# A change to a kernel

A Trainium2 kernel in raw Bass. Each change is traced through the code before it is run; then its result is given, and at the end why.

## The inputs

From the reference program:

~~~python
D_MODEL = 2048
BATCH = 1
SEQ = 512
DEPTH = 2
PLE_DIM = 256
HEAD_DIM = 128
NSA_HEADS = D_MODEL // 256
NSA_KV_GROUPS = 2
NSA_HPG = NSA_HEADS // NSA_KV_GROUPS
NSA_WIDTH = NSA_HEADS * HEAD_DIM
KV_W = NSA_KV_GROUPS * HEAD_DIM
CMP_LEN = 32
CMP_STRIDE = 16
SEL_BLOCK = 64
SEL_TOPK = 16
WINDOW = 512
Q_BLOCK = 128
HG_HEADS = D_MODEL // 256
HG_DK = 128
HG_DV = 128
HG_WIDTH = HG_HEADS * HG_DV
HG_CHUNK = 64
CONV_CH = D_MODEL
CONV_K = 31
N_EVEN = (DEPTH + 1) // 2
N_ODD = DEPTH // 2
DEEPNORM_ALPHA = (2.0 * DEPTH) ** 0.25
DEEPNORM_BETA = (8.0 * DEPTH) ** -0.25
LN_EPS = 1e-5
EVEN_SPLITS = (NSA_WIDTH, KV_W, KV_W, KV_W, KV_W, KV_W, KV_W, NSA_HEADS * 3, NSA_WIDTH,
               HG_HEADS * HG_DK, HG_HEADS * HG_DK, HG_WIDTH, HG_WIDTH)
EVEN_IN = sum(EVEN_SPLITS)
kernel_name = "hybrid_nsa_hgrn2_conformer_deepnorm"
_drawn_inputs = setup_inputs
def setup_inputs(seed: int = 0) -> dict:
    key = jax.random.key(seed)
    ks = jax.random.split(key, 24)
    def nrm(k, shape, scale):
        return jax.random.normal(k, shape, jnp.float32) * scale
    cw = CMP_LEN * HEAD_DIM
    return {
        'x': nrm(ks[0], (BATCH, SEQ, D_MODEL), 1.0),
        'p': nrm(ks[1], (DEPTH, BATCH, SEQ, PLE_DIM), 1.0),
        'ev_w_in': nrm(ks[2], (N_EVEN, D_MODEL, EVEN_IN), D_MODEL ** -0.5),
        'ev_cmp_pe_k': nrm(ks[3], (N_EVEN, CMP_LEN, HEAD_DIM), 0.1),
        'ev_cmp_w1_k': nrm(ks[4], (N_EVEN, cw, HEAD_DIM), cw ** -0.5),
        'ev_cmp_w2_k': nrm(ks[5], (N_EVEN, HEAD_DIM, HEAD_DIM), HEAD_DIM ** -0.5),
        'ev_cmp_pe_v': nrm(ks[6], (N_EVEN, CMP_LEN, HEAD_DIM), 0.1),
        'ev_cmp_w1_v': nrm(ks[7], (N_EVEN, cw, HEAD_DIM), cw ** -0.5),
        'ev_cmp_w2_v': nrm(ks[8], (N_EVEN, HEAD_DIM, HEAD_DIM), HEAD_DIM ** -0.5),
        'ev_hg_norm': 1.0 + nrm(ks[9], (N_EVEN, HG_WIDTH), 0.1),
        'hgrn_lb': nrm(ks[10], (N_EVEN, HG_HEADS * HG_DK), 1.0),
        'ev_w_out': nrm(ks[11], (N_EVEN, NSA_WIDTH + HG_WIDTH, D_MODEL),
                        (NSA_WIDTH + HG_WIDTH) ** -0.5 * DEEPNORM_BETA),
        'od_w_in': nrm(ks[12], (N_ODD, D_MODEL, 3 * CONV_CH), D_MODEL ** -0.5),
        'od_conv_w': nrm(ks[13], (N_ODD, CONV_K, CONV_CH), CONV_K ** -0.5),
        'od_conv_b': nrm(ks[14], (N_ODD, CONV_CH), 0.02),
        'od_ln_g': 1.0 + nrm(ks[15], (N_ODD, CONV_CH), 0.1),
        'od_ln_b': nrm(ks[16], (N_ODD, CONV_CH), 0.02),
        'od_w_out': nrm(ks[17], (N_ODD, CONV_CH, D_MODEL), CONV_CH ** -0.5 * DEEPNORM_BETA),
        'post_ln_g': 1.0 + nrm(ks[18], (DEPTH, D_MODEL), 0.1),
        'post_ln_b': nrm(ks[19], (DEPTH, D_MODEL), 0.02),
        'ple_w': nrm(ks[20], (DEPTH, PLE_DIM, D_MODEL), PLE_DIM ** -0.5),
        'ple_gate_w': nrm(ks[21], (DEPTH, D_MODEL, D_MODEL), D_MODEL ** -0.5),
    }
def setup_inputs(seed=0):
    import zlib
    import numpy as np
    out = dict(_drawn_inputs(seed))
    spreads = {}
    factors = {'ev_cmp_pe_k': 8.0,
     'ev_cmp_w1_k': 8.0,
     'ev_cmp_w2_k': 8.0,
     'ev_cmp_pe_v': 8.0,
     'ev_hg_norm': 4.736,
     'od_conv_b': 8.0,
     'od_ln_g': 3.973,
     'od_ln_b': 24.696}
    for name, (base, spread) in spreads.items():
        noise = np.random.default_rng([zlib.crc32(name.encode()), seed]).standard_normal(out[name].shape)
        drawn = base * np.exp(spread * noise) if base else spread * noise
        out[name] = __import__('jax').numpy.asarray(drawn.astype(out[name].dtype))
    for name, factor in factors.items():
        out[name] = (out[name] * factor).astype(out[name].dtype)
    return out
~~~

## The kernel

This version passes the check below. Parts that the changes do not touch are left out, as marked.

~~~python
import numpy as np
from contextlib import ExitStack
import concourse.bass as bass
from concourse import mybir
P = 128
T = 512
D = 2048
KC = D // P
NT = T // P
HEADS = 8
GROUPS = 2
HPG = HEADS // GROUPS
CMP_LEN, CMP_STRIDE = 32, 16
NCMP = T // CMP_STRIDE - 1
CONV_K = 31
PLE_K = 2
ALPHA = (2.0 * 2) ** 0.25
EPS = 1e-5
C_FIRST = 6
WARM_UP = 14
LAG = 6
NEG = -1e30
LN_FLOOR = 2.0 ** -63
W_KV = 0
W_HEAD = 13
W_PLE = ((61, 78), (143, 160))
W_OUT = (62, 144)
W_GATE = (79, 161)
W_CONV = 95
W_TILES = 177
G_PLE = ((61, 85), (157, 181))
G_OUT = (69, 165)
G_GATE = (93, 189)
G_CONV = 109
HALVES = (64, 32, 16, 8, 4, 2, 1)
LEVELS = 8
HALF = P // 2
MASKS = P + len(HALVES) * HALF
C_LNG = 0
C_LNB = C_LNG + 32
C_CG = C_LNB + 32
C_CB = C_CG + KC
C_CBIAS = C_CB + KC
C_CW = C_CBIAS + KC
C_NORM = C_CW + KC * CONV_K
C_LBRAW = C_NORM + HEADS
C_PE = C_LBRAW + HEADS
C_SLOPE = C_PE + 2 * CMP_LEN
C_SEEN = C_SLOPE + HEADS
C_ID = C_SEEN + 1
C_DIST = C_ID + P
C_DISTC = C_DIST + T
C_TILE = C_DISTC + NT * NCMP
NPAR = C_TILE + NT
# ... lines 55 to 61 left out
    tt = np.arange(NT)[None, :, None] * P + t[:, :, None]
# ... lines 63 to 72 left out
LN_COUNTS = dict(
# ... lines 74 to 76 left out
    def __init__(self, base, mul=0, var=0):
        self.base, self.mul, self.var = base, mul, var
    def n(self, off=0):
        return self.var * self.mul + (self.base + off) if self.mul else self.base + off
    def half(self, off=0):
        return self.var * (self.mul // 2) + (self.base // 2 + off) if self.mul else self.base // 2 + off
    def plus(self, k):
        return Idx(self.base + k, self.mul, self.var)
    @property
    def slot(self):
        return self.base % 2
def wait(eng, sem, value):
    if not isinstance(value, int) or value > 0:
        eng.wait_ge(sem, value)
def build(nc, xT, wall, w1, w2, pT, par_in, masks_in, out):
    F = mybir.dt.float32
    R = mybir.dt.float32r
    U8 = mybir.dt.uint8
    ALU = mybir.AluOpType
    ACT = mybir.ActivationFunctionType
    ds = bass.ds
    x2_dram = nc.dram_tensor("x2_residual", [P, KC * T], F).ap()
    with ExitStack() as ctx:
        def sb(name, shape, dt=F):
            return ctx.enter_context(nc.sbuf_tensor(name, shape, dt))
        sems = {}
        def S(name):
            if name not in sems:
                sems[name] = ctx.enter_context(nc.semaphore(name))
            return sems[name]
# ... lines 107 to 111 left out
        Y = sb("Y", [P, KC * T])
        Z = sb("Z", [P, KC * T])
        tmp = sb("tmp", [P, 2688])
        par = sb("par", [P, NPAR])
        msk = sb("msk", [P, MASKS], U8)
        ones = sb("ones", [P, P])
        p_hi = sb("p_hi", [P, PLE_K, T], R)
        p_lo = sb("p_lo", [P, PLE_K, T], R)
        bias = sb("bias", [P, T + NT * NCMP])
# ... lines 121 to 129 left out
        lb = sb("lb", [P, 4, HEADS])
        ident = par[:, C_ID:C_ID + P]
        def pcol(c, j):
            return par[:, ds(j + c, 1)] if not isinstance(j, int) else par[:, c + j:c + j + 1]
        def chunk(buf, j):
            return buf[:, ds(j * T, T)] if not isinstance(j, int) else buf[:, j * T:(j + 1) * T]
        ksT, kwT, vs, vw = [[Z[:, (2 * n + g) * T:(2 * n + g + 1) * T] for g in range(GROUPS)] for n in range(4)]
        ZU = 8 * T
# ... lines 138 to 156 left out
        AT = tmp[:, 4 * T:5 * T]
# ... lines 158 to 161 left out
        p_raw0 = vT2 = tmp[:, 0:2 * T]
# ... lines 163 to 171 left out
        UW = T + CONV_K - 1
        U = [tmp[:, n * UW:(n + 1) * UW] for n in range(2)]
# ... lines 174 to 178 left out
        POFF = (0, 128, 384, 768)
        TOFF = (0, 512, 1024, 896)
        def prob_of(ti):
            return prob[:, POFF[ti]:POFF[ti] + (ti + 1) * P]
        def pb(name):
            return ctx.enter_context(nc.psum_tensor(name, [P, T], F))
        G = [pb("G0"), pb("G1")]
        X = [pb("X0"), pb("X1"), pb("X2")]
        TB = [pb("T0"), pb("T1"), pb("T2")]
        O = X[0]
        LEVEL_AT = ((X[1], 0), (X[2], 0), (X[2], 256), (TB[2], 0), (X[0], 0), (X[0], 256), (X[1], 0), (X[1], 256))
        LEVEL_BANK_DONE = (1, 3, 3, 4, 6, 6, 8, 8)
        SCORES = ((3, X[0], 0), (2, X[1], 0), (0, X[1], 3 * P), (1, X[2], 0))
        def drained(g):
            return S(f"bank_free{g.slot}"), g.half(1)
        def frees(ins, g):
            ins.then_inc(S(f"bank_free{g.slot}"), 1)
        def landed(w):
            return S(f"w_landed{w.slot}"), w.half(1) * 16
        def after(name, n, steps):
            return S(name), steps + LN_COUNTS[name] * n
        def quarter(q):
            return slice(q * D // 4, (q + 1) * D // 4)
        def quarter_landed(n, q):
            return f"w_landed{n}" if q == 3 else f"w{n}_landed_{q}"
        def head_tile(h, k):
            return Idx(W_HEAD + 6 * h + k) if isinstance(h, int) else Idx(W_HEAD + k, 6, h)
        def before(w):
            return Idx(w.base - 6, w.mul, w.var)
# ... lines 208 to 223 left out
        def _(pool):
            pool.wait_ge(S("w_landed1"), 16)
            pool.dma_start(par[:, :], par_in).then_inc(S("par_landed"), 16)
            pool.dma_start(p_raw0, pT[0]).then_inc(S("p0_landed"), 16)
            pool.dma_start(w1_sb[0], w1[0]).then_inc(S("w1k_landed"), 16)
            pool.dma_start(w1_sb[1], w1[1]).then_inc(S("w1v_landed"), 16)
            pool.dma_start(w2_sb, w2).then_inc(S("w2_landed"), 16)
            pool.wait_ge(S("p_split"), 1)
            pool.dma_start(p_raw0[:, 0:MASKS], masks_in).then_inc(S("msk_landed"), 16)
            def residual(layer):
                for n in range(4):
                    pool.wait_ge(S(f"act_split{layer}"), 4 * (n + 1))
                    src = (xT, x2_dram)[layer][:, n * 4 * T:(n + 1) * 4 * T]
                    pool.dma_start(Y[:, n * 4 * T:(n + 1) * 4 * T], src).then_inc(S(f"res_landed{layer}_{n}"), 16)
            def x1_low(layer):
                for j in range(KC):
                    pool.wait_ge(S(f"x1_hi{layer}"), j + 1)
                    pool.tensor_tensor(a_lo[:, j, :], chunk(Y, j), a_hi[:, j, :].bitcast(F), ALU.subtract).then_inc(
                        S(f"x1_split{layer}"), 1)
            def store(layer):
                dst = (x2_dram, out)[layer]
                with pool.Fori(0, KC) as j:
                    pool.wait_ge(S(f"x_out{layer}"), j + 1)
                    pool.dma_start(chunk(dst, j), chunk(Y, j)).then_inc(S(f"stored{layer}"), 16)
# ... lines 248 to 252 left out
            def split(k, i=0):
                w = Idx(W_CONV + k, 0 if isinstance(i, int) else 10, i)
                pool.wait_ge(S("w_hi"), w.n(1))
                pool.wait_ge(S("w_split"), w.n())
                pool.tensor_tensor(w_lo[:, w.slot, :], w_raw[:, w.slot, :], w_hi[:, w.slot, :].bitcast(F),
                                   ALU.subtract).then_inc(S("w_split"), 1)
            def passed():
                pool.sem_inc(S("pool_passed"), 1)
            def sum_c(j):
                pool.wait_ge(S("conv_done"), j + 2)
                pool.wait_ge(S("first_summed"), j + 1)
                passed()
                pool.tensor_tensor(ln_sum, ln_sum, chunk(Y, j), ALU.add).then_inc(S("first_summed"), 1)
            def centre_c(c):
                pool.wait_ge(S("conv_done"), c + 2)
                passed()
                pool.tensor_tensor(chunk(Y, c), chunk(Y, c), c_shift, ALU.subtract).then_inc(S("centred"), 1)
                pool.wait_ge(*after("centred", 1, c + 1))
                pool.wait_ge(*after("c_summed", 1, c))
                passed()
                pool.tensor_tensor(ln_sum, ln_sum, chunk(Y, c), ALU.add).then_inc(S("c_summed"), 1)
                pool.wait_ge(*after("squared", 1, c + 1))
                pool.wait_ge(*after("sq_summed", 1, c))
                pool.tensor_tensor(c_sqs, c_sqs, c_sq[0], ALU.add).then_inc(S("sq_summed"), 1)
# ... lines 277 to 302 left out
        def _(pe):
            def mm(o, l, r, start=True, stop=True):
                return pe.matmul(o, l, r, start=start, stop=stop)
            def gemm(w, g, acts=None):
                pe.wait_ge(S("w_split"), w.n(1))
                wait(pe, S(f"bank_free{g.slot}"), g.half())
                o = G[g.slot][:, :]
                for k in range(KC):
                    if acts:
                        pe.wait_ge(S(acts), k + 1)
                    hi, lo = w_hi[:, w.slot, k * P:(k + 1) * P], w_lo[:, w.slot, k * P:(k + 1) * P]
                    mm(o, hi, a_hi[:, k, :], k == 0, False)
                    mm(o, hi, a_lo[:, k, :], False, False)
                    last = mm(o, lo, a_hi[:, k, :], False, k == KC - 1)
                last.then_inc(S("gemm_done"), 1)
# ... lines 318 to 339 left out
            def gemms(w, g, n):
                with pe.Fori(0, n // 2) as i:
                    for k in range(2):
                        gemm(Idx(w + k, 2, i), Idx(g + k, 2, i))
# ... lines 344 to 388 left out
            def scores(g, keys, cmp_too, sem):
                for ti, bank, at in SCORES:
                    n = (ti + 1) * P
                    last = mm(bank[:, at:at + n], qT[:, ti * P:(ti + 1) * P], keys[g][:, 0:n])
                if cmp_too:
                    for ti in range(NT):
                        last = mm(X[2][:, 256 + 32 * ti:256 + 32 * ti + NCMP], qT[:, ti * P:(ti + 1) * P],
                                  kcT[:, g * NCMP:(g + 1) * NCMP])
                last.then_inc(S(sem), 1)
            def turn_probs(cmp_too, sem):
                if cmp_too:
                    pe.transpose(TB[2][:, 256:384], probc, ident)
                for ti in range(NT):
                    for mj in range(ti + 1):
                        at = TOFF[mj] + (ti - mj) * P
                        last = pe.transpose(TB[at // T][:, at % T:at % T + P], prob_of(ti)[:, mj * P:(mj + 1) * P], ident)
                last.then_inc(S(sem), 1)
            def values(v, g, start, stop):
                for mj in range(NT):
                    n = T - mj * P
                    last = mm(O[:, mj * P:T], v[g][:, mj * P:(mj + 1) * P], probT[:, TOFF[mj]:TOFF[mj] + n],
                              start and mj == 0, stop and mj == NT - 1)
                return last
# ... lines 412 to 429 left out
            def state_sums(h):
                pe.wait_ge(S("kp_ready"), h)
                pe.wait_ge(S("vi_ready"), h)
                for c in range(NT - 1):
                    at = slice(c * P, (c + 1) * P)
                    last = mm(TB[2][:, at], kp[:, at], vi[:, at])
                last.then_inc(S("sums_done"), 1)
            def hgrn_out(h):
                pe.wait_ge(S("level_copied"), h * LEVELS)
                pe.wait_ge(S("state_ready"), h)
                for c in range(NT):
                    at = slice(c * P, (c + 1) * P)
                    last = mm(TB[0][:, at], vi[:, at], AT[:, at], True, c == 0)
                    if c:
                        last = mm(TB[0][:, at], state[:, (c - 1) * P:c * P], qg[:, at], False, True)
                last.then_inc(S("o_done"), 1)
            def head(h, g, first=False):
# ... lines 447 to 504 left out
                for l in range(4, LEVELS):
                    level(h, l)
            pe.wait_ge(S("par_landed"), 16)
            head(0, 0, first=True)
            with pe.Fori(1, HPG) as h:
                head(h, 0)
            with pe.Fori(HPG, HEADS) as h:
                head(h, 1)
            ple_pack(0, 0, range(0, 4))
            state_sums(HEADS)
            ple_pack(0, 0, range(4, 8))
            hgrn_out(HEADS)
            def last_square():
                pe.wait_ge(S("sq_ready"), HEADS)
                mm(X[1][:, :], ones[:, :], sq_h).then_inc(S("ms_done"), 1)
            def to_tokens(bank, src):
                for m in range(NT):
                    last = mm(bank[:, m:m + 1], src[:, m * P:(m + 1) * P], ones[:, 0:1])
                return last
            def shift(sem, n):
                pe.wait_ge(sem, n)
                mm(X[0][:, :], ones[:, :], ln_sum).then_inc(S("shift_done"), 1)
            def token_mean(n):
                pe.wait_ge(*after("shift_ready", n, 1))
                pe.wait_ge(*after("c_summed", n, KC))
                to_tokens(X[0], ln_sum).then_inc(S("mean_sum"), 1)
            def token_var(n, sqs):
                pe.wait_ge(*after("sq_summed", n, KC))
                to_tokens(TB[2], sqs).then_inc(S("var_sum"), 1)
            def spread_mean(n, diag):
                pe.wait_ge(*after("diag_d", n, 1))
                mm(X[1][:, :], ones[:, :], diag).then_inc(S("mean_spread"), 1)
            def spread_dev(n):
                pe.wait_ge(*after("diag_r", n, 1))
                mm(X[2][:, :], ones[:, :], diag_r).then_inc(S("dev_spread"), 1)
# ... lines 540 to 562 left out
            shift(S("first_summed"), C_FIRST + 1)
            gemms(W_CONV + 20, G_CONV + 20, 22)
            token_mean(1)
            token_var(1, c_sqs)
            spread_mean(1, c_diag_d)
            gemm(Idx(W_CONV + 42), Idx(G_CONV + 42))
            spread_dev(1)
            gemms(W_CONV + 43, G_CONV + 43, 4)
            gemm(Idx(W_CONV + 47), Idx(G_CONV + 47))
            ple_pack(1, 0)
            second_part(1)
        @block.scalar
        def _(act):
            f = act.activation
            def split(w):
                act.wait_ge(*landed(w))
                if w.mul or w.base >= 2:
                    act.wait_ge(S("gemm_done"), w.n(-1))
                f(w_hi[:, w.slot, :], w_raw[:, w.slot, :], ACT.Copy).then_inc(S("w_hi"), 1)
            def high(j, sem):
                f(a_hi[:, j, :], chunk(Y, j), ACT.Copy).then_inc(S(sem), 1)
            def split_quarter(n, q):
                act.wait_ge(S(quarter_landed(n, q)), 16)
                f(w_hi[:, n, quarter(q)], w_raw[:, n, quarter(q)], ACT.Copy).then_inc(S("w_hi" if q == 3 else "quarter_hi"), 1)
            for q in range(4):
                split_quarter(0, q)
                act.wait_ge(S(f"x_landed{q}"), 16)
                for k in range(4 * q, 4 * q + 4):
                    f(a_hi[:, k, :], chunk(Z, k), ACT.Copy).then_inc(S("x_hi"), 1)
                split_quarter(1, q)
            act.wait_ge(S("p0_landed"), 16)
            f(p_hi[:, :, :].rearrange("p k t -> p (k t)"), p_raw0, ACT.Copy).then_inc(S("p_hi"), 1)
            act.wait_ge(S("lb_step"), 1)
            f(lb[:, 0, :], lb[:, 0, :], ACT.Exp).then_inc(S("lb_exp"), 1)
            for i in range(1, 13):
                split(Idx(i + 1))
                t = Idx(i - 1)
                act.wait_ge(S("gemm_done"), i)
                if 4 <= t.base < 8:
                    frees(f((ksT + kwT)[t.base - 4], G[t.slot][:, :], ACT.Copy), t)
                if 8 <= t.base < 12:
                    n = t.base - 8
                    wait(act, S("v_turned"), n - 1)
                    if n == 0:
                        act.wait_ge(S("masks_ready"), 1)
                    frees(f(vT2[:, (n % 2) * T:(n % 2 + 1) * T], G[t.slot][:, :], ACT.Copy), t)
                if i == 6:
                    act.wait_ge(S("cmp_hidden"), 2)
                    f(gel_k, X[0][:, 0:GROUPS * NCMP], ACT.Gelu_apprx_tanh).then_inc(S("gelu_done"), 1)
                    act.wait_ge(S("pads_set"), 2)
                    src = X[1][:, 0:GROUPS * NCMP].rearrange("p (g n) -> p g n", g=GROUPS)
                    for g in range(GROUPS):
                        dst = gel_v[:, g * P:(g + 1) * P].rearrange("p (t n) -> p t n", t=NT)[:, :, 0:NCMP]
                        f(dst, src[:, g:g + 1, :].broadcast_to([P, NT, NCMP]), ACT.Gelu_apprx_tanh).then_inc(S("gelu_done"), 1)
            def prev_hz(h, hz):
                act.wait_ge(S("gemm_done"), hz.n(1))
                f(sg, G[hz.slot][:, :], ACT.Sigmoid).then_inc(S("sg_hz"), 1)
                act.wait_ge(S("vi_turned"), h)
                act.wait_ge(S("decay_q"), h)
                f(vi, TB[0][:, :], ACT.Copy).then_inc(S("vi_ready"), 1)
            def prev_square(h):
                act.wait_ge(S("o_done"), h)
                f(sq_h, TB[0][:, :], ACT.Square).then_inc(S("sq_ready"), 1)
                f(osb, TB[0][:, :], ACT.Copy).then_inc(S("o_copied"), 1)
            def prev_rms(h):
                act.wait_ge(S("ms_ready"), h)
                f(rst_h, rst_h, ACT.Ln).then_inc(S("rms_log"), 1)
                act.wait_ge(S("rms_log"), h)
                f(rst_h, rst_h, ACT.Exp, scale=-0.5).then_inc(S("rms_inv"), 1)
            def head(h, first=False):
                w = [head_tile(h, k) for k in range(7)]
                def exps(tiles, o):
                    for ti in tiles:
                        f(prob_of(ti), prob_of(ti), ACT.Exp, bias=nmx[:, o + ti:o + ti + 1],
                          accum_out=rsum[:, o + ti:o + ti + 1]).then_inc(S("exps"), 1)
                def decay(e):
                    act.wait_ge(S("gap"), h * 13 + min(2 * e + 2, 13))
                    buf = ring[e % 3] if e < 6 else pair
                    f(buf, buf, ACT.Exp).then_inc(S("decay"), 1)
                split(w[1])
                if first:
                    act.wait_ge(S("gemm_done"), W_HEAD)
                    frees(f(gT, G[0][0:3 * HEADS, :], ACT.Sigmoid), Idx(12))
                else:
                    prev_hz(h, before(w[5]))
                split(w[2])
                act.wait_ge(S("gemm_done"), w[0].n(1))
                if not first:
                    act.wait_ge(S("level_done"), h * LEVELS)
                frees(f(qT, G[w[0].slot][:, :], ACT.Copy, scale=P ** -0.5), w[0])
                split(w[3])
                act.wait_ge(S("gemm_done"), w[1].n(1))
# ... lines 655 to 663 left out
                for ti in range(NT):
                    f(probc31[:, ti, :], probc31[:, ti, :], ACT.Exp, bias=nmx[:, 4 + ti:5 + ti],
                      accum_out=rsum[:, 4 + ti:5 + ti]).then_inc(S("exps"), 1)
                split(w[4])
# ... lines 668 to 671 left out
                act.wait_ge(S("turned_s"), h + 1)
                f(probT[:, 0:T], TB[0][:, :], ACT.Copy).then_inc(S("probT_a"), 1)
                act.wait_ge(S("neg_max"), h * 2 + 2)
                exps(range(NT), 8)
# ... lines 676 to 678 left out
                act.wait_ge(S("turned_w"), h + 1)
                f(probT[:, 0:T], TB[0][:, :], ACT.Copy).then_inc(S("probT_a"), 1)
                act.wait_ge(S("gemm_done"), w[3].n(1))
                act.wait_ge(S("logf"), h + 1)
# ... lines 683 to 689 left out
                act.wait_ge(S("attn_done"), h + 1)
                frees(f(viT, G[w[4].slot][:, :], ACT.Copy), w[4])
                if not first:
                    act.wait_ge(S("y_hgrn"), h)
                f(qg, gg, ACT.Exp).then_inc(S("decay_q"), 1)
                act.wait_ge(S("gap_k"), h + 1)
                f(kpT, kpT, ACT.Exp).then_inc(S("decay_k"), 1)
                for e in range(3, 7):
                    decay(e)
            head(0, first=True)
            with act.Fori(1, HEADS) as h:
                head(h)
            def ple_out(layer, u, c):
                g = Idx(G_PLE[layer][u] + c)
                if c == 7:
                    act.wait_ge(S("gemm_done"), W_PLE[layer][u] + 1)
                else:
                    act.wait_ge(S("ple_done"), 14 * layer + 7 * u + c + 1)
                frees(f(chunk(Z, 8 * u + c), G[g.slot][:, :], ACT.Copy), g)
            prev_hz(HEADS, Idx(W_PLE[0][0] - 1))
            split(Idx(W_OUT[0]))
            for c in range(8):
                ple_out(0, 0, c)
                high(c, "act_hi0")
            split(Idx(W_OUT[0] + 1))
            prev_square(HEADS)
            for c in range(8, KC - 1):
                high(c, "act_hi0")
            def square(n, c, dst, used):
                act.wait_ge(*after("centred", n, c + 1))
                if used is not None:
                    act.wait_ge(*after("sq_summed", n, used))
                f(dst, chunk(Y, c), ACT.Square).then_inc(S("squared"), 1)
            def deviation(n):
                var, dev = stat[:, 2 * NT:3 * NT], stat[:, 3 * NT:4 * NT]
                act.wait_ge(*after("var", n, 1))
                f(dev, var, ACT.Ln).then_inc(S("ln_log"), 1)
                act.wait_ge(*after("ln_log", n, 1))
                f(dev, dev, ACT.Exp, scale=-0.5).then_inc(S("ln_guess"), 1)
            def second_part(layer):
                w, g = W_OUT[layer], G_OUT[layer]
                if layer == 0:
                    prev_rms(HEADS)
                    act.wait_ge(S("y_hgrn"), HEADS)
                    high(KC - 1, "act_hi0")
                n_ln = 2 * layer
                with act.Fori(0, KC // 4) as i:
                    for k in range(2):
                        split(Idx(w + 2 + k, 2, i))
                split(Idx(w + 10))
                for c in range(3):
                    square(n_ln, c, ln_sq[c % 2], 1 if c == 2 else None)
                with act.Fori(0, 3) as i:
                    for k in range(2):
                        split(Idx(w + 11 + k, 2, i))
                        for n in range(2):
                            c = 3 + 2 * k + n
                            square(n_ln, i * 4 + c, ln_sq[c % 2], i * 4 + (c - 1))
                split(Idx(w + 17))
                square(n_ln, KC - 1, ln_sq[1], KC - 2)
                ple_out(layer, 1, 0)
                ple_out(layer, 1, 1)
                deviation(n_ln)
                def x1_high(j):
                    act.wait_ge(S(f"x1_ready{layer}"), j + 1)
                    high(j, f"x1_hi{layer}")
                for c in range(2, 6):
                    ple_out(layer, 1, c)
                for j in range(KC):
                    if j == 0:
                        ple_out(layer, 1, 6)
                    if j == 1:
                        ple_out(layer, 1, 7)
                    if j == 2:
                        split(Idx(w + 18))
                    act.wait_ge(*after("normed", n_ln, j + 1))
                    f(chunk(Y, j), chunk(Y, j), ACT.Identity, scale=pcol(C_LNG + KC * layer, j),
                      bias=pcol(C_LNB + KC * layer, j)).then_inc(S(f"x1_ready{layer}"), 1)
                    if j:
                        x1_high(j - 1)
                x1_high(KC - 1)
                def gate(w, g, n_out):
                    act.wait_ge(S("gemm_done"), w.n(1))
                    wait(act, S(f"x_out{layer}"), n_out)
                    frees(f(ln_sq[g.slot], G[g.slot][:, :], ACT.Sigmoid), g)
                w, g = W_GATE[layer], G_GATE[layer]
                for j in range(2):
                    split(Idx(w + j + 2))
                    gate(Idx(w + j), Idx(g + j), 0)
                with act.Fori(1, KC // 2 - 1) as i:
                    for k in range(2):
                        split(Idx(w + 2 + k, 2, i))
                        gate(Idx(w + k, 2, i), Idx(g + k, 2, i), i * 2 + (k - 1))
                gate_end = W_GATE[layer] + KC
                if gate_end < W_TILES:
                    split(Idx(gate_end))
                gate(Idx(gate_end - 2), Idx(g + KC - 2), KC - 3)
                if layer == 0:
                    act.wait_ge(S("gemm_done"), W_CONV)
                    for j in range(3):
                        act.wait_ge(S("x_out0"), j + 1)
                        high(j, "x2_hi")
                gate(Idx(gate_end - 1), Idx(g + KC - 1), KC - 2)
            second_part(0)
            for j in range(3, KC):
                act.wait_ge(S("x_out0"), j + 1)
                high(j, "x2_hi")
                if j == 8:
                    split(Idx(W_CONV + 1))
            act.wait_ge(S("p1_landed"), 16)
            f(p_hi[:, :, :].rearrange("p k t -> p (k t)"), p_raw1, ACT.Copy).then_inc(S("p_hi"), 1)
            def c_tile(k, i=0):
                mul = 0 if isinstance(i, int) else 10
                return Idx(W_CONV + k, mul, i), Idx(G_CONV + k, mul, i)
            def silu_z(k, j, i=0):
                w, g = c_tile(k, i)
                act.wait_ge(S("gemm_done"), w.n(1))
                frees(f(chunk(Z, j), G[g.slot][:, :], ACT.Silu), g)
            def gate_b(k, a, i):
                w, g = c_tile(k, i)
                act.wait_ge(S("gemm_done"), w.n(1))
                act.wait_ge(*drained(c_tile(a, i)[1]))
                frees(f(conv_sg, G[g.slot][:, :], ACT.Sigmoid), g)
            def conv_slots(i, squares):
                for k in range(10):
                    split(c_tile(k + 2, i)[0])
                    if k in (0, 2, 5, 7):
                        gate_b(k, k - (2 if k in (0, 5) else 1), i)
                    if k in (4, 9):
                        silu_z(k, i * 2 + k // 5, i)
                    if squares and k >= 3:
                        square(1, i * 7 + (k - 17), c_sq[0], i * 7 + (k - 17))
            with act.Fori(0, 2) as i:
                conv_slots(i, False)
            act.wait_ge(*after("shift_done", 1, 1))
            f(c_shift, X[0][:, :], ACT.Copy, scale=1.0 / (C_FIRST * P)).then_inc(S("shift_ready"), 1)
            act.wait_ge(S("p_split"), 2)
            with act.Fori(2, 4) as i:
# ... lines 828 to 835 left out
            for q in range(4):
# ... lines 837 to 840 left out
                for j in range(4 * q, 4 * q + 4):
                    act.wait_ge(*after("normed", 1, j + 1))
                    f(chunk(Y, j), chunk(Y, j), ACT.Silu, scale=pcol(C_CG, j), bias=pcol(C_CB, j)).then_inc(S("silu_c"), 1)
            split(Idx(W_CONV + 48))
            silu_z(46, 14)
            split(Idx(W_OUT[1]))
            silu_z(47, 15)
            for c in range(KC):
                if c < 8:
                    act.wait_ge(S("gated"), c + 1)
                    ple_out(1, 0, c)
                if c == 8:
                    split(Idx(W_OUT[1] + 1))
# ... lines 854 to 857 left out
        def _(dve):
            tt, ts, stt = dve.tensor_tensor, dve.tensor_scalar, dve.scalar_tensor_tensor
            def split(w):
                dve.wait_ge(S("w_hi"), w.n(1))
                tt(w_lo[:, w.slot, :], w_raw[:, w.slot, :], w_hi[:, w.slot, :].bitcast(F), ALU.subtract).then_inc(S("w_split"), 1)
            def low(j, src, hi_sem, sem, n=None):
                dve.wait_ge(S(hi_sem), j + 1)
                tt(a_lo[:, j, :], src, a_hi[:, j, :].bitcast(F), ALU.subtract).then_inc(S(sem), 1)
            def p_low(raw, n):
                dve.wait_ge(S("p_hi"), n)
                tt(p_lo[:, :, :].rearrange("p k t -> p (k t)"), raw,
                   p_hi[:, :, :].rearrange("p k t -> p (k t)").bitcast(F), ALU.subtract).then_inc(S("p_split"), 1)
            def wait_alone(*waits):
                for sem, value in waits:
                    dve.wait_ge(S(sem), value)
                if not isinstance(value, int):
                    dve.sem_inc(S("passed"), 1)
            def value_tile(n):
                dve.wait_ge(S("v_turned"), n + 1)
                dve.tensor_copy((vs + vw)[n], TB[n % 2][:, :]).then_inc(S("v_ready"), 1)
            dve.memset(ones[:, :], 1.0).then_inc(S("ones_set"), 1)
            dve.memset(gel_v, 0.0).then_inc(S("pads_set"), 1)
            dve.memset(probc, 0.0).then_inc(S("pads_set"), 1)
            def split_quarter(n, q):
                dve.wait_ge(*((S("w_hi"), n + 1) if q == 3 else (S("quarter_hi"), 2 * q + n + 1)))
                tt(w_lo[:, n, quarter(q)], w_raw[:, n, quarter(q)], w_hi[:, n, quarter(q)].bitcast(F), ALU.subtract).then_inc(
                    S("w_split" if q == 3 else "quarter_split"), 1)
            for q in range(4):
                split_quarter(0, q)
                for k in range(4 * q, 4 * q + 4):
                    low(k, chunk(Z, k), "x_hi", "x_split")
                split_quarter(1, q)
            p_low(p_raw0, 1)
            dve.wait_ge(S("par_landed"), 16)
            raw = par[:, C_LBRAW:C_LBRAW + HEADS]
            tt(lb[:, 0, :], raw, raw, ALU.subtract).then_inc(S("lb_step"), 1)
            for i in range(1, 13):
                split(Idx(i + 1))
                t = Idx(i - 1)
                if t.base < 4:
                    n, g = t.base // 2, t.base % 2
                    dve.wait_ge(S("gemm_done"), i)
                    dve.wait_ge(S("x_split"), KC)
                    src = G[t.slot][:, :].rearrange("p (n l) -> p l n", l=CMP_STRIDE)
                    for half in range(2):
                        ls = slice(half * CMP_STRIDE, (half + 1) * CMP_STRIDE)
                        pe_col = par[:, C_PE + CMP_LEN * n:C_PE + CMP_LEN * (n + 1)][:, ls].unsqueeze(2)
                        last = tt(blk[n][:, ls, g * NCMP:(g + 1) * NCMP], src[:, :, half:half + NCMP],
                                  pe_col.broadcast_to([P, CMP_STRIDE, NCMP]), ALU.add)
                    frees(last, t)
                if i == 5:
                    dve.wait_ge(S("msk_landed"), 16)
                    dve.tensor_copy(msk[:, :], p_raw0[:, 0:MASKS]).then_inc(S("masks_ready"), 1)
                    dve.wait_ge(S("lb_exp"), 1)
                    dve.reciprocal(lb[:, 1, :], lb[:, 0, :]).then_inc(S("lb_step"), 1)
                    dve.wait_ge(S("lb_step"), 2)
                    tt(lb[:, 1, :], lb[:, 0, :], lb[:, 1, :], ALU.mult).then_inc(S("lb_step"), 1)
                    dve.wait_ge(S("lb_step"), 3)
                    tt(lb[:, 2, :], lb[:, 1, :], lb[:, 1, :], ALU.subtract).then_inc(S("lb_step"), 1)
                    dve.wait_ge(S("lb_step"), 4)
                    ts(lb[:, 3, :], lb[:, 2, :], -1.0, 1.0, ALU.mult, ALU.add).then_inc(S("lb_step"), 1)
                if i == 8:
                    dve.wait_ge(S("cmp_done"), 1)
                    dve.tensor_copy(kcT[:, :], X[2][:, 0:GROUPS * NCMP]).then_inc(S("cmp_ready"), 1)
                    dve.tensor_copy(vc4[:, :, :].rearrange("p g d -> p (g d)"), TB[2][:, 0:GROUPS * P]).then_inc(S("cmp_ready"), 1)
                if 10 <= i:
                    value_tile(i - 10)
            def prev_hz(h, hz):
                dve.wait_ge(S("kp_turned"), h)
                dve.tensor_copy(kp, TB[1][:, :]).then_inc(S("kp_ready"), 1)
                dve.wait_ge(S("sg_hz"), h)
                frees(tt(hz_s, G[hz.slot][:, :], sg, ALU.mult), hz)
            def prev_state(h):
                dve.wait_ge(S("sums_done"), h)
                dve.tensor_copy(state[:, 0:P], TB[2][:, 0:P]).then_inc(S("state_step"), 1)
                dve.wait_ge(S("state_step"), h * 2 - 1)
                stt(state[:, P:2 * P], state[:, 0:P], eglast[:, 1:2], TB[2][:, P:2 * P], op0=ALU.mult, op1=ALU.add).then_inc(
                    S("state_step"), 1)
                dve.wait_ge(S("state_step"), h * 2)
                stt(state[:, 2 * P:3 * P], state[:, P:2 * P], eglast[:, 2:3], TB[2][:, 2 * P:3 * P], op0=ALU.mult,
                    op1=ALU.add).then_inc(S("state_ready"), 1)
            def prev_ms(h):
                dve.wait_ge(S("ms_done"), h)
                ts(rst_h, X[1][:, :], 1.0 / P, EPS, ALU.mult, ALU.add).then_inc(S("ms_ready"), 1)
            def prev_y(h):
                dve.wait_ge(S("rms_inv"), h)
                tt(osb, osb, rst_h, ALU.mult).then_inc(S("o_normed"), 1)
                dve.wait_ge(S("o_normed"), h)
                stt(chunk(Y, h + (HEADS - 1)), osb, pcol(C_NORM - 1, h), hz_s, op0=ALU.mult, op1=ALU.mult).then_inc(S("y_hgrn"), 1)
            def head(h, first=False):
                w = [head_tile(h, k) for k in range(7)]
                def logits(tiles, branch):
                    for ti, bank, at in SCORES:
                        n = (ti + 1) * P
                        m = 4 * branch + ti
                        dve.tensor_tensor_reduce(out=prob_of(ti), in0=bias[:, T - n:T], in1=bank[:, at:at + n], scale=1.0,
                                                 scalar=-3e38, op0=ALU.add, op1=ALU.max, accum_out=mx[:, m:m + 1]).then_inc(
                                                     S("logits"), 1)
                def normalise(branch_cols, n_exps, n_norms):
                    lo, hi = branch_cols[0][0], branch_cols[-1][0] + 4
                    dve.wait_ge(S("exps"), h * 12 + n_exps)
                    dve.reciprocal(rg[:, lo:hi], rsum[:, lo:hi]).then_inc(S("norms"), 1)
                    dve.wait_ge(S("norms"), h * 5 + n_norms)
                    for c, b in branch_cols:
                        gcol = gates[:, ds(h * 3 + b, 1), :].rearrange("p a t -> p (a t)") if not first else gates[:, b, :]
                        tt(rg[:, c:c + 4], rg[:, c:c + 4], gcol, ALU.mult).then_inc(S("norms"), 1)
                    dve.wait_ge(S("norms"), h * 5 + n_norms + len(branch_cols))
                def halves(e, buf):
                    v = buf.rearrange("p (b n) -> p b n", n=2 * HALVES[e])
                    return v[:, :, 0:HALVES[e]], v[:, :, HALVES[e]:2 * HALVES[e]]
                def gap(e):
                    if e == 6:
                        g1, g2 = halves(e, gg)
                        tt(pair.unsqueeze(2), g2, g1, ALU.subtract).then_inc(S("gap"), 1)
                        return
                    g1, g2 = halves(e, gg)
                    r1, r2 = halves(e, ring[e % 3])
                    ref = g1[:, :, HALVES[e] - 1:HALVES[e]].broadcast_to(list(g1.shape))
                    tt(r1, ref, g1, ALU.subtract).then_inc(S("gap"), 1)
                    tt(r2, g2, ref, ALU.subtract).then_inc(S("gap"), 1)
                def gate_level(e):
                    dve.wait_ge(S("decay"), h * 7 + (e + 1))
                    if e == 6:
                        tt(pair.unsqueeze(2), pair.unsqueeze(2), halves(e, qq)[1], ALU.mult).then_inc(S("level_ready"), 1)
                        return
                    r1, r2 = halves(e, ring[e % 3])
                    k1, _ = halves(e, kk)
                    _, q2 = halves(e, qq)
                    tt(r1, r1, k1, ALU.mult).then_inc(S("level_k"), 1)
                    tt(r2, r2, q2, ALU.mult).then_inc(S("level_ready"), 1)
# ... lines 988 to 1010 left out
                if first:
# ... lines 1012 to 1015 left out
                    gc = gates[:, :, :].rearrange("p (h b) t -> p h b t", b=3)[:, :, 0, 0]
                    ts(gc, gc, pcol(C_SEEN, 0), None, ALU.mult).then_inc(S("gates_step"), 1)
                    dve.wait_ge(S("gates_step"), 2)
                else:
                    prev_state(h)
                slope = pcol(C_SLOPE, h)
                ts(bias[:, 0:T], par[:, C_DIST:C_DIST + T], slope, None, ALU.mult).then_inc(S("bias_ready"), 1)
                ts(bias[:, T:], par[:, C_DISTC:C_DISTC + NT * NCMP], slope, None, ALU.mult).then_inc(S("bias_ready"), 1)
                split(w[3])
                dve.wait_ge(S("sg_nz"), h + 1)
# ... lines 1026 to 1028 left out
                for ti in range(NT):
                    dve.tensor_tensor_reduce(out=probc31[:, ti, :], in0=bias[:, T + ti * NCMP:T + (ti + 1) * NCMP],
                                             in1=X[2][:, 256 + 32 * ti:256 + 32 * ti + NCMP], scale=1.0, scalar=-3e38,
                                             op0=ALU.add, op1=ALU.max, accum_out=mx[:, 4 + ti:5 + ti]).then_inc(S("logits"), 1)
# ... lines 1033 to 1052 left out
                tt(probcT.rearrange("p (c t) -> p c t", c=NT), TB[2][:, 256:384].unsqueeze(1).broadcast_to([P, NT, P]),
                   par[:, C_TILE:C_TILE + NT].unsqueeze(2).broadcast_to([P, NT, P]), ALU.mult).then_inc(S("probT_v"), 1)
                normalise(((8, 2),), 12, 4)
                for ti in range(NT):
# ... lines 1057 to 1082 left out
                tt(kpT.rearrange("p (c t) -> p c t", c=NT), g4[:, :, P - 1:P].broadcast_to([P, NT, P]), g4,
                   ALU.subtract).then_inc(S("gap_k"), 1)
                dve.wait_ge(S("level_done"), h * LEVELS + 4)
                for e in range(3, 7):
# ... lines 1087 to 1112 left out
            def centre(n, c):
                tt(chunk(Y, c), chunk(Y, c), c_shift if n == 1 else ln_shift, ALU.subtract).then_inc(S("centred"), 1)
            def add_last(n, c, sqs, sq):
                dve.wait_ge(*after("centred", n, c + 1))
                dve.wait_ge(*after("c_summed", n, c))
                tt(ln_sum, ln_sum, chunk(Y, c), ALU.add).then_inc(S("c_summed"), 1)
                dve.wait_ge(*after("squared", n, c + 1))
                dve.wait_ge(*after("sq_summed", n, c))
                tt(sqs, sqs, sq, ALU.add).then_inc(S("sq_summed"), 1)
            def statistics(n, diag_of_mean, between=None):
                mean, off, var, dev, rr = [stat[:, k * NT:(k + 1) * NT] for k in range(5)]
                def spread(dst, src):
                    return tt(dst.rearrange("p (c t) -> p c t", c=NT), ident.unsqueeze(1).broadcast_to([P, NT, P]),
                              src.unsqueeze(2).broadcast_to([P, NT, P]), ALU.mult)
# ... lines 1127 to 1149 left out
            def minus_mean(j):
                tt(chunk(Y, j), chunk(Y, j), X[1][:, :], ALU.subtract).then_inc(S("less_mean"), 1)
            def over_deviation(n, j):
                dve.wait_ge(*after("less_mean", n, j + 1))
                tt(chunk(Y, j), chunk(Y, j), X[2][:, :], ALU.mult).then_inc(S("normed"), 1)
            def second_part(layer):
                w, g = W_OUT[layer], G_OUT[layer]
                n_ln = 2 * layer
                def out_chunk(w, g, j):
                    dve.wait_ge(S("gemm_done"), w.n(1))
                    frees(stt(chunk(Y, j), chunk(Y, j), ALPHA, G[g.slot][:, :], op0=ALU.mult, op1=ALU.add), g)
# ... lines 1161 to 1176 left out
                def centre_all(cs, slot, others):
                    for c in cs:
                        tt(chunk(Y, c), chunk(Y, c), ln_shift, ALU.subtract).then_inc(S("centred"), 1)
                    for n, c in enumerate(cs):
                        dve.wait_ge(*after("centred", n_ln, c + 1))
# ... lines 1182 to 1219 left out
                def gate(g, j, n_gate):
                    dve.wait_ge(*drained(g))
                    tt(ln_sq[g.slot], ln_sq[g.slot], chunk(Z, j), ALU.mult).then_inc(S("ple_gated"), 1)
                    dve.wait_ge(S("ple_gated"), n_gate)
                    tt(chunk(Y, j), chunk(Y, j), ln_sq[g.slot], ALU.add).then_inc(S(f"x_out{layer}"), 1)
# ... lines 1225 to 1249 left out
            EVEN, ODD = TB[0][:, :], TB[1][:, :]
            def conv(j, k, i, u):
# ... lines 1252 to 1256 left out
                for n in range(CONV_K):
                    src, acc = U[u][:, n:n + T], (EVEN, ODD)[n % 2]
                    cw = par[:, ds(j * CONV_K + (C_CW + n), 1)]
                    if n == 0:
                        dve.wait_ge(S("conv_done"), j + 1)
                        ts(acc, src, cw, pcol(C_CBIAS, j), ALU.mult, ALU.add).then_inc(S("tap"), 1)
                    elif n == 1:
                        ts(acc, src, cw, None, ALU.mult).then_inc(S("tap"), 1)
# ... lines 1265 to 1283 left out
            def gate_c(j):
                dve.wait_ge(S("silu_c"), j + 1)
                if j >= 12:
                    dve.wait_ge(*drained(Idx(G_CONV + 32 + j)))
                tt(chunk(Y, j), chunk(Y, j), chunk(Z, j), ALU.mult).then_inc(S("gated"), 1)
# ... lines 1289 to 1308 left out
def chunks(a):
    return np.ascontiguousarray(a.reshape(-1, P, a.shape[-1]).transpose(1, 0, 2)).reshape(P, -1)
def tiles(w):
    n = w.shape[1] // P
    return w.reshape(KC, P, n, P).transpose(2, 1, 0, 3).reshape(n, P, D)
def kernel(x, p, ev_w_in, ev_cmp_pe_k, ev_cmp_w1_k, ev_cmp_w2_k, ev_cmp_pe_v, ev_cmp_w1_v, ev_cmp_w2_v, ev_hg_norm,
# ... lines 1315 to 1327 left out
    def ple(layer):
        w = np.asarray(ple_w)[layer].reshape(PLE_K, P, 2, 8, P)
        return w.transpose(2, 1, 3, 0, 4).reshape(2, P, D)
# ... lines 1331 to 1338 left out
    def vec(v):
        return np.asarray(v).reshape(-1, P).T
    cols, masks = constants()
    taps = np.asarray(od_conv_w)[0].reshape(CONV_K, KC, P).transpose(2, 1, 0).reshape(P, -1)
    par = np.concatenate([vec(post_ln_g), vec(post_ln_b), vec(od_ln_g), vec(od_ln_b), vec(od_conv_b), taps,
                          vec(ev_hg_norm), vec(hgrn_lb), np.asarray(ev_cmp_pe_k)[0].T, np.asarray(ev_cmp_pe_v)[0].T, cols], axis=1)
    def w1(w):
        return np.asarray(w)[0].reshape(CMP_LEN, P, P).transpose(1, 0, 2).reshape(P, -1)
# ... lines 1347 to 1357 left out
    args = [nc.dram_tensor(n, v.shape, mybir.dt.from_np(v.dtype), kind="ExternalInput").ap() for n, v in arrays.items()]
    out = nc.dram_tensor("out", (P, KC * T), mybir.dt.float32, kind="ExternalOutput").ap()
# ... lines 1360 to 1364 left out
~~~

## The check

Each version is built for the chip and then run in the instruction-level simulator with its race detector on. The run must end, and the outputs must be finite and agree with the reference within bounds. A version can fail by a data race, a semaphore race, a deadlock, NaN or inf, wrong values, a read of memory that it has not written, or a refusal by the build. The simulator fills memory that was never written with NaN and refuses most reads of bytes that still belong to an earlier tile.

## Change 1, to the kernel above

~~~diff
--- before.py
+++ after.py
@@ -590,13 +590,15 @@
                 for k in range(4 * q, 4 * q + 4):
                     f(a_hi[:, k, :], chunk(Z, k), ACT.Copy).then_inc(S("x_hi"), 1)
                 split_quarter(1, q)
-            act.wait_ge(S("p0_landed"), 16)
-            f(p_hi[:, :, :].rearrange("p k t -> p (k t)"), p_raw0, ACT.Copy).then_inc(S("p_hi"), 1)
-            act.wait_ge(S("lb_step"), 1)
-            f(lb[:, 0, :], lb[:, 0, :], ACT.Exp).then_inc(S("lb_exp"), 1)
             for i in range(1, 13):
                 split(Idx(i + 1))
                 t = Idx(i - 1)
+                if i == 2:
+                    act.wait_ge(S("p0_landed"), 16)
+                    f(p_hi[:, :, :].rearrange("p k t -> p (k t)"), p_raw0, ACT.Copy).then_inc(S("p_hi"), 1)
+                if i == 3:
+                    act.wait_ge(S("lb_step"), 1)
+                    f(lb[:, 0, :], lb[:, 0, :], ACT.Exp).then_inc(S("lb_exp"), 1)
                 act.wait_ge(S("gemm_done"), i)
                 if 4 <= t.base < 8:
                     frees(f((ksT + kwT)[t.base - 4], G[t.slot][:, :], ACT.Copy), t)
@@ -751,22 +753,21 @@
                 ple_out(layer, 1, 1)
                 deviation(n_ln)
                 def x1_high(j):
-                    act.wait_ge(S(f"x1_ready{layer}"), j + 1)
+                    act.wait_ge(S("x1_ready"), layer * KC + j + 1)
                     high(j, f"x1_hi{layer}")
-                for c in range(2, 6):
+                for c in range(2, 5):
                     ple_out(layer, 1, c)
                 for j in range(KC):
-                    if j == 0:
-                        ple_out(layer, 1, 6)
-                    if j == 1:
-                        ple_out(layer, 1, 7)
-                    if j == 2:
-                        split(Idx(w + 18))
                     act.wait_ge(*after("normed", n_ln, j + 1))
                     f(chunk(Y, j), chunk(Y, j), ACT.Identity, scale=pcol(C_LNG + KC * layer, j),
-                      bias=pcol(C_LNB + KC * layer, j)).then_inc(S(f"x1_ready{layer}"), 1)
-                    if j:
+                      bias=pcol(C_LNB + KC * layer, j)).then_inc(S("x1_ready"), 1)
+                    if j >= 4:
                         x1_high(j - 1)
+                    elif j < 3:
+                        x1_high(j)
+                        ple_out(layer, 1, j + 5)
+                    if j == 3:
+                        split(Idx(w + 18))
                 x1_high(KC - 1)
                 def gate(w, g, n_out):
                     act.wait_ge(S("gemm_done"), w.n(1))
@@ -887,17 +888,18 @@
                 for k in range(4 * q, 4 * q + 4):
                     low(k, chunk(Z, k), "x_hi", "x_split")
                 split_quarter(1, q)
-            p_low(p_raw0, 1)
-            dve.wait_ge(S("par_landed"), 16)
-            raw = par[:, C_LBRAW:C_LBRAW + HEADS]
-            tt(lb[:, 0, :], raw, raw, ALU.subtract).then_inc(S("lb_step"), 1)
             for i in range(1, 13):
                 split(Idx(i + 1))
                 t = Idx(i - 1)
+                if i == 2:
+                    p_low(p_raw0, 1)
+                    raw = par[:, C_LBRAW:C_LBRAW + HEADS]
+                    tt(lb[:, 0, :], raw, raw, ALU.subtract).then_inc(S("lb_step"), 1)
                 if t.base < 4:
                     n, g = t.base // 2, t.base % 2
                     dve.wait_ge(S("gemm_done"), i)
                     dve.wait_ge(S("x_split"), KC)
+                    dve.wait_ge(S("par_landed"), 16)
                     src = G[t.slot][:, :].rearrange("p (n l) -> p l n", l=CMP_STRIDE)
                     for half in range(2):
                         ls = slice(half * CMP_STRIDE, (half + 1) * CMP_STRIDE)
~~~

### Trace

1. The diff, hunk by hunk.
 - ACT start: the `p_hi` copy (wait `p0_landed`, reads `p_raw0`) moves into the 12-trip loop at i == 2. The `lb` Exp (wait `lb_step` 1) moves to i == 3.
 - ACT `second_part`: `x1_ready{layer}` becomes one semaphore `x1_ready`, waited at `layer * KC + j + 1`.
 - Same function: the early `ple_out` range shrinks from 2..5 to 2..4. Outs 5, 6, 7 follow j = 0, 1, 2. `split(Idx(w + 18))` moves from before the normed wait of j = 2 to the end of j = 3. `x1_high` runs at once for j < 3.
 - DVE start: `p_low` and the first `lb` subtraction move to i == 2. `par_landed` is now waited in the `t.base < 4` branch.

2. ACT and DVE start: is there a cycle?
 - ACT i=1: `split(Idx(2))` waits `gemm_done` 1.
 - DVE i=1: splits tile 2, waits `gemm_done` 1, `x_split` 16 and `par_landed` 16, then frees bank 0 (t=0).
 - ACT i=2: `split(Idx(3))` waits `gemm_done` 2, then `p0_landed`, then increments `p_hi` to 1.
 - DVE i=2: splits tile 3 on `w_hi` 4, which ACT issued before its `p_hi` copy, then `p_low` waits `p_hi` 1, then `lb_step` becomes 1, then t=1 is handled and bank 1 freed.
 - ACT i=3: `split(Idx(4))` waits `gemm_done` 3. The third gemm needs `w_split` 3 and `bank_free0` 1, both from DVE i=1. ACT then waits `lb_step` 1 from DVE i=2.
 - DVE i=3: waits `w_hi` 5, issued by ACT before its `lb_step` wait. Every edge points backwards, so no cycle forms.
 - The Pool DMAs of `par` and `p_raw0` wait only for `w_landed1`, which needs none of this.

3. Is `par` read before it lands? The first DVE read is now `pe_col` at i=1, after the new `par_landed` wait in that branch. The `raw` read at i=2 follows in the same stream, and i=1 has t.base 0, so the wait has executed. ACT reaches `lb` through `lb_step`, incremented after that wait. Bytes and order are covered.

4. Does the later read of `p_raw0` meet the masks DMA or `vT2`?
 - Pool loads masks into `p_raw0[:, 0:MASKS]` only after `p_split` 1. `p_split` follows the DVE read of `p_raw0`, and that read waited for ACT's `p_hi`. Both readers precede the DMA.
 - DVE i=5 waits `msk_landed`, and `p_split` was raised at i=2, so Pool can run.
 - `vT2` is first written at ACT i=9 (t.base 8) after `masks_ready`. The chain holds.
 - At DVE i=1, `blk` is now written before `p_low` reads `p_raw0`. `MASKS` is 128 + 7*64 = 576 columns. The declaration of `blk` is left out; in the earlier order a masks DMA ran without an order against the `blk` writes, so an overlap with those 576 columns would have raced there. Columns 576 to 1023 are not settled by a printed line.

5. The `lb` chain. i=5 on DVE waits `lb_exp` 1 from ACT i=3. ACT i=3 depends on no DVE trip later than i=2. `reciprocal` still follows the Exp, and the later `lb_step` values 2 to 5 keep their meaning because the same five increments remain. The p_hi float32r copy has unchanged operands.

6. Can the shared `x1_ready` be met by wrong increments? ACT is the sole printed incrementer and the sole printed waiter. Layer 0 raises it 1..16; layer 1 waits 17..32. For layer 1, j = 0 the wait is 17, reached only by the first layer-1 Identity. The last is 32. No printed line waits on the old names; DVE lines of `second_part` are left out and would have to agree.

7. Coverage of `x1_high`. j=0,1,2 give `x1_high(0)`, `(1)`, `(2)`. j=3 gives none. j=4 gives 3, a middle j=9 gives 8, j=15 gives 14, and the tail gives 15. Sixteen calls in ascending order, so Pool's `x1_hi{layer}` counts still name the right chunk. At each immediate call the `x1_ready` wait separates the Identity write of Y from the Copy read.

8. `x1_high(0)` now overwrites `a_hi[:, 0, :]` before outs 5 to 7. Can an output gemm still read it? `normed` 1 needs the deviation, built from the squares of all 16 Y chunks. Each chunk comes from `out_chunk`, which waits on its own `gemm_done`, so all output gemms are finished. The PLE matmuls have their own operands `p_hi`, `p_lo`; the `ple_pack` body is left out. The overwrite is ordered.

9. Bank hand-over for the delayed outs.
 - Layer 0 has G indices 85 + c. Pack 7 is g=92, slot 0, and its bank is released by out 5 (g=90).
 - Before the change outs 0 to 6 ran before the first normed wait. Now only 0 to 4 do, which lets PE finish packs 0 to 6.
 - If PE issued `spread_dev` after pack 7, then `normed` 1 would wait for X[2], PE for out 5, and ACT for `normed` 1. The PE `second_part` placing the packs is left out, so this is open. Packs 5 or 6 placed between `token_var` and `spread_dev` are still harmless.
 - Once `normed` 1 arrives, out 5 frees pack 7, out 6 (g=91) frees gate bank g=93, and out 7 frees g=94.

10. `split(Idx(w + 18))` is tile 80 in layer 0: it waits `gemm_done` 79, the PLE tile 78. That needs pack 7, released by out 5 at j=0, and out 7 at j=2 already waits 79. The slot-0 overwrite is safe. The split now requires `normed` 4 instead of 2. A DVE `split` of tile 80 placed among the first normed chunks would hang; that DVE part is left out. The first gate gemm needs tile 79, whose `split(Idx(w + 17))` stays early.

11. Do the later Z writes reach readers in time? Outs 5, 6, 7 write chunks 13, 14, 15. DVE `gate` waits `drained(g)`, raised by an ACT Sigmoid much later in the same in-order ACT queue, and that increment follows the Z writes. Layer 1 has the same structure, with tile W_OUT[1]+18 = 162 and G base 181.

12. Weighing. The start-up move closes fully on the printed semaphores, except for the unprinted extent of `blk`. The x1 reorder is consistent in counts, data and slots. What remains is a possible hang through the unprinted PE pack order or the DVE split position. The riskiest new access is the earlier `x1_high(0)` overwrite of `a_hi`, closed by `act.wait_ge(*after("normed", n_ln, j + 1))`. The forecast is a pass, with deadlock as the main alternative.

Verdict before the run: it passes the check (chance of passing: 70 in 100).

### Result

The version passed the check.

## Why change 1 passed

A near version failed with a data race:

~~~text
RaceCondition: Single-core race (core 0)
READ(par) without proper synchronization with prior op WRITE(par) that updates par_landed to 16, but this READ only waited on par_landed >= 0. The prior op is SDMA packets on SWDGE queue 0 (qPoolDynamic) engines 0,1,2,3,4,5,6,7,8,9,10,11,12,13,14,15 (#0 on engine 0).
Prior Instruction I-96 :  PL DMACopy wait:S[w_landed1]>=16 out=[dt.float32@par_set:[[1465, 128], [1, 1465]]] in=[dt.float32@par_in_set:[[1465, 128], [1, 1465]]] queue=qPoolDynamic mode=Copy oob_is_err=True cce_op=AluOpType.bypass single_packet=False ant_dge_precooked=False  update:S[par_landed]+=16
[cut]
~~~

From that version to this one:

~~~diff
--- before.py
+++ after.py
@@ -754,20 +754,19 @@
                 deviation(n_ln)
                 def x1_high(j):
-                    act.wait_ge(S(f"x1_ready{layer}"), j + 1)
+                    act.wait_ge(S("x1_ready"), layer * KC + j + 1)
                     high(j, f"x1_hi{layer}")
-                for c in range(2, 6):
+                for c in range(2, 5):
                     ple_out(layer, 1, c)
                 for j in range(KC):
-                    if j == 0:
-                        ple_out(layer, 1, 6)
-                    if j == 1:
-                        ple_out(layer, 1, 7)
-                    if j == 2:
-                        split(Idx(w + 18))
                     act.wait_ge(*after("normed", n_ln, j + 1))
                     f(chunk(Y, j), chunk(Y, j), ACT.Identity, scale=pcol(C_LNG + KC * layer, j),
-                      bias=pcol(C_LNB + KC * layer, j)).then_inc(S(f"x1_ready{layer}"), 1)
-                    if j:
+                      bias=pcol(C_LNB + KC * layer, j)).then_inc(S("x1_ready"), 1)
+                    if j >= 4:
                         x1_high(j - 1)
+                    elif j < 3:
+                        x1_high(j)
+                        ple_out(layer, 1, j + 5)
+                    if j == 3:
+                        split(Idx(w + 18))
                 x1_high(KC - 1)
                 def gate(w, g, n_out):
@@ -901,4 +900,5 @@
                     dve.wait_ge(S("gemm_done"), i)
                     dve.wait_ge(S("x_split"), KC)
+                    dve.wait_ge(S("par_landed"), 16)
                     src = G[t.slot][:, :].rearrange("p (n l) -> p l n", l=CMP_STRIDE)
                     for half in range(2):
~~~

The place that could most easily have broken is DVE's first read of `par`. The original kernel ran `dve.wait_ge(S("par_landed"), 16)` before the whole 12-trip loop. The change removes that line and moves the `raw` read to i == 2. At i = 1, however, t.base is 0, so `pe_col = par[:, C_PE + ...]` is read a trip earlier.

The new wait in the `t.base < 4` branch precedes that read, and the later `raw` read follows it in DVE's own stream. The rule comes from the message and the DMA page: a reader of DMA-written bytes must be ordered after the full completion count, here 16.

The near version lacks exactly this wait. Its message says the READ of `par` "only waited on par_landed >= 0". The reading instruction is cut; it is likely the `pe_col` add at i = 1. The other differing lines, in `second_part`, read `par` on ACT in both versions.

The `x1_ready` merge keeps its counts: 1 to 16 for layer 0, then 17 to 32 for layer 1, with ACT as the only printed user. The early `high(0)` overwrite of `a_hi` stands behind `act.wait_ge(*after("normed", n_ln, j + 1))`.

On a chip. No chip run of this version is shown, and a pass in the simulator leaves that open.

The trace in hindsight. The forecast was right. Step 3 decided it: it placed the first `par` read at i = 1 and found the new wait ahead of it. Steps 8 to 10 rested partly on left-out lines: the PE order around pack 7, and where DVE splits tile 80. The run settles for the simulator that neither hangs. Step 4 left open whether `blk` overlaps columns 576 to 1023 of `p_raw0`, which `p_low` now reads after the first `blk` write. The correct values make a harmful overlap unlikely. Step 6's doubt about unseen users of the old `x1_ready` names is likewise closed by the run ending.

To carry over. When a DMA wait that stood before a loop is removed and the read beside it moves inside, look for every other read of that buffer on the same engine, and check that the replacement wait precedes the earliest one.
